# A change to a kernel

A Trainium2 kernel in raw Bass. Each change is traced through the code before it is run; then its result is given, and at the end why.

## The inputs

From the reference program:

~~~python
D_MODEL = 2048
BATCH = 1
SEQ = 256
DEPTH = 1
GRID_W = 64
CTX_LEN = 256
N_MIXERS = 3
N_LAYERS_A = (DEPTH + 2) // N_MIXERS
N_LAYERS_B = (DEPTH + 1) // N_MIXERS
N_LAYERS_C = DEPTH // N_MIXERS
NORM_EPS = 1e-6
ROPE_THETA = 10000.0
SSM_D_INNER = 2 * D_MODEL
SSM_HEAD_DIM = 64
SSM_HEADS = SSM_D_INNER // SSM_HEAD_DIM
SSM_STATE = 128
SSM_GROUPS = 8
SSM_CONV = 3
SSM_CHUNK = 128
SSM_CONV_DIM = SSM_D_INNER + 2 * SSM_GROUPS * SSM_STATE
SSM_IN_DIM = SSM_D_INNER + SSM_CONV_DIM + 2 * SSM_HEADS
HEAD_DIM = 128
WIN_HEADS = D_MODEL // HEAD_DIM
WIN_KV_HEADS = 4
WINDOW = 128
BLOCK = 128
DIFF_HEADS = D_MODEL // (2 * HEAD_DIM)
MOE_GROUPS = 4
MOE_EXPERTS_PER_GROUP = 8
MOE_EXPERTS = MOE_GROUPS * MOE_EXPERTS_PER_GROUP
MOE_TOP_K = 2
MOE_D_FF = D_MODEL // 4
MOE_BLOCK = 128
F32 = jnp.float32
kernel_name = "hybrid_ssd_swa_diffattn_hmoe_dit"
~~~

The reference program's inputs, by name, type and shape:

~~~text
x: float32 [1, 256, 2048]
c: float32 [1, 2048]
ctx: float32 [1, 256, 2048]
c_ctx: float32 [2048]
ada_w: float32 [1, 2048, 12288]
ada_b: float32 [1, 12288]
norm_g: float32 [1, 2, 2048]
ssm_w_in: float32 [1, 2048, 10368]
ssm_conv_w: float32 [1, 3, 6144]
ssm_conv_b: float32 [1, 6144]
ssm_a_log: float32 [1, 2, 64]
ssm_dt_bias: float32 [1, 2, 64]
ssm_d: float32 [1, 64]
ssm_norm_g: float32 [1, 4096]
ssm_w_out: float32 [1, 4096, 2048]
win_w_qkv: float32 [0, 2048, 3072]
win_q_g: float32 [0, 128]
win_k_g: float32 [0, 128]
win_sinks: float32 [0, 16]
win_w_out: float32 [0, 2048, 2048]
diff_w_qkv: float32 [0, 2048, 6144]
diff_q_g: float32 [0, 128]
diff_k_g: float32 [0, 128]
diff_lam: float32 [0, 4, 128]
diff_subln_g: float32 [0, 256]
diff_w_out: float32 [0, 2048, 2048]
moe_w_group: float32 [1, 2048, 4]
moe_b_group: float32 [1, 4]
moe_w_expert: float32 [1, 2048, 32]
moe_b_expert: float32 [1, 32]
moe_w_gate: float32 [1, 32, 2048, 512]
moe_w_up: float32 [1, 32, 2048, 512]
moe_w_down: float32 [1, 32, 512, 2048]
~~~

## The kernel

This version passes the check below. Parts that the changes do not touch are left out, as marked.

~~~python
from contextlib import ExitStack
import numpy as np
import concourse.bass as bass
from concourse import mybir
F32 = mybir.dt.float32
F32R = mybir.dt.float32r
I32 = mybir.dt.int32
U32 = mybir.dt.uint32
ALU = mybir.AluOpType
ACT = mybir.ActivationFunctionType
AX_X = mybir.AxisListType.X
P = 128
EPS = 1e-6
NEG = -1.0e30
CHUNKS = [("B", 0), ("C", 0), ("x", 0), ("z", 0), ("z", 1), ("x", 1), ("z", 2), ("z", 3), ("x", 2), ("x", 3)]
NCH = len(CHUNKS)
CONV_AT = {0: 0, 1: 1, 2: 2, 5: 3, 8: 4, 9: 5}
TURN_AT = {0: 0, 2: 1, 5: 2, 8: 3, 9: 4}
NCONV, NTURN = len(CONV_AT), len(TURN_AT)
TURN_BEFORE = {0: -1, 2: 1, 5: 0, 8: 2, 9: 3}
NADA = 8
ADA_STEP = {0: 0, 1: 1, 2: 2, 3: 3, 5: 4, 6: 5, 7: 6, 8: 7}
LOADS = [("w", 0)] + [t for n in range(NCH - 1) for t in [("w", n + 1)] + ([("a", ADA_STEP[n])] if n in ADA_STEP else [])]
RAW = 3
SLOTS = 64
def build(nc, t):
    D = t["x"].shape[2]
    L = t["x"].shape[1]
    LC = t["ctx"].shape[1]
    T = L + LC
    KC = D // P
    TT = L // P
    DI = t["ssm_norm_g"].shape[1]
    IC = DI // P
    HEADS = t["ssm_d"].shape[1]
    CD = t["ssm_conv_w"].shape[2]
    GN = (CD - DI) // 2
    GROUPS = GN // P
    R = HEADS // GROUPS
    GC = IC // GROUPS
# ... lines 41 to 45 left out
    ADA1 = 2 * KC
    ADA2 = 4 * KC
    NB1 = ADA1 // 4
    assert L == 256 and LC == 256 and R == 8 and GC == 4 and ADA2 == NADA * GROUPS and TT == 2
    FRONT = ADA1 + 1
    FSLOT = [0, 1, 2, 3, 4, 5, 6] * 2 + [7, 8, 3, 4, 5, 6, 7, 8, 3, 4, 5, 6, 7, 8, 4, 6, 7, 8, 4]
    FNTH = [FSLOT[:pos].count(FSLOT[pos]) for pos in range(len(FSLOT))]
    PRE = RAW * FSLOT.count(0)
    assert len(FSLOT) == FRONT and FSLOT.count(0) == FSLOT.count(1) == FSLOT.count(2)
    BLOCK_PAIRS = [(j, NB1 // 2 + j) for j in range(NB1 // 2)]
    A1_ORDER = [blk for pair in BLOCK_PAIRS for blk in pair]
    DT_POS = 4 * NB1 // 2
# ... lines 58 to 63 stand in the diff
    NQ = 4
    NT = 2 * NQ + FC
    WC = 3 * P
    w_in = t["ssm_w_in"][0].rearrange("(k p) n -> p k n", p=P)
# ... lines 68 to 74 stand in the diff
    Z0, X0, B0, C0, DT0 = 0, DI, 2 * DI, 2 * DI + GN, 2 * DI + 2 * GN
    def w_in_at(g, n):
        kind, c = CHUNKS[n]
        return {"z": Z0 + 512 * g + P * c, "x": X0 + 512 * g + P * c, "B": B0 + P * g, "C": C0 + P * g}[kind]
    def conv_col(g, n):
        kind, c = CHUNKS[n]
        return {"x": GC * g + c, "B": IC + g, "C": IC + GROUPS + g}[kind]
    with ExitStack() as ctx:
        def sb(name, shape, dt=F32):
            return ctx.enter_context(nc.sbuf_tensor(name, shape, dt))
        def sem(name):
            return ctx.enter_context(nc.semaphore(name))
        ident = sb("ident", [P, P])
        ones = sb("ones", [P, P])
# ... lines 89 to 93 left out
        adab = packs[:, 0, 0:96]
        g0col, g1col = packs[:, 1, 96:112], packs[:, 1, 112:128]
        ngcol = packs[:, 2, 96:128]
# ... lines 97 to 102 left out
        arow = sb("arow", [P, 512])
# ... lines 104 to 108 left out
        ssq = sb("ssq", [P, 8])
        rms = sb("rms", [P, 8])
        rstd = sb("rstd", [P, 8])
# ... lines 112 to 117 left out
        def at(name, kb, shape, dt=F32):
            size = int(np.prod(shape[1:])) * 4
            assert kb * KB + size <= ARENA, name
            return nc.alloc_sbuf_tensor_at(name, shape, dt, offset=base + int(kb * KB))
        hTh = at("hTh", 0, [P, KC, T], F32R)
        hTl = at("hTl", 32, [P, KC, T], F32R)
        raw = at("raw", 64, [P, RAW, D])
        whi = at("whi", 88, [P, 2, D], F32R)
        wlo = at("wlo", 104, [P, 2, D], F32R)
# ... lines 127 to 132 left out
        zs = at("zs", 164, [P, GC, L])
        dx = at("dx", 168, [P, GC, L])
        st = at("st", 172, [P, 2, 512])
        bT = at("bT", 176, [P, L])
        cT = at("cT", 177, [P, L])
# ... lines 138 to 147 stand in the diff
        prow = at("prow", 184, [P, 3, P])
        sqr0 = at("sqr0", 186, [P, D])
        dtw = at("dtw", 120, [P, 8, T])
# ... lines 151 to 168 stand in the diff
        iota_r = at("iota_r", 194, [P, RPAD])
        strict = at("strict", 193, [P, P])
        iota_e = at("iota_e", 51, [P, NE])
        rt = at("rt", 48, [P, TT, 11, NE])
        pick = at("pick", 186, [P, TT, 3, NE])
# ... lines 174 to 185 stand in the diff
        gsb = at("gsb", 28, [P, FF])
        gTb = at("gTb", 184, [P, L])
# ... lines 188 to 194 left out
        banks = [ctx.enter_context(nc.psum_tensor(f"bank{i}", [P, 512], F32)) for i in range(8)]
        TURN, CBK, STK = banks[3], banks[4], [banks[5], banks[4]]
# ... lines 197 to 203 stand in the diff
        s_x = [sem(f"s_xin{i}") for i in range(2)]
        s_fr = [sem(f"s_fr{i}") for i in range(6)]
        s_const = sem("s_const")
        s_raw = [sem(f"s_raw{i}") for i in range(RAW)]
# ... lines 208 to 210 left out
        s_mean = sem("s_mean")
# ... lines 212 to 217 left out
        s_ada = [sem(f"s_adaq{i}") for i in range(4)]
# ... lines 219 to 222 left out
        s_hi = sem("s_hi")
        s_lo = sem("s_lo")
        s_win = sem("s_win")
        s_wh = sem("s_wh")
        s_drain = sem("s_drain")
        s_cvA = sem("s_cvA")
        s_cvB = sem("s_cvB")
        s_th = sem("s_th")
        s_prod = sem("s_prod")
        s_T = sem("s_T")
        s_Tev = sem("s_Tev")
# ... lines 234 to 255 left out
        s_st = sem("s_st")
        s_stev = sem("s_stev")
# ... lines 258 to 263 stand in the diff
        s_azero = sem("s_azero")
        s_asum = sem("s_asum")
        s_adaev = sem("s_adaev")
        s_ads = sem("s_ads")
        s_yld = [sem(f"s_yld{i}") for i in range(GROUPS)]
# ... lines 269 to 283 stand in the diff
        s_h2 = sem("s_h2")
        s_h2h = sem("s_h2h")
# ... lines 286 to 323 left out
        def a_view(slot):
            return raw[:, slot, :].rearrange("p (k n) -> p k n", k=4)
# ... lines 326 to 333 left out
        def raw_of(pos):
            return pos % RAW
# ... lines 336 to 341 left out
        def _(sp):
            def front_load(pos):
                if pos == DT_POS:
                    src = w_in[:, :, DT0:DT0 + P]
                    dst = front_tile(pos).rearrange("p (k n) -> p k n", k=KC)
                else:
                    a = pos - (pos > DT_POS)
                    src = ada_tile(A1_ORDER[a // 4], a % 4)
                    dst = front_tile(pos).rearrange("p (k n) -> p k n", k=4)
# ... lines 351 to 369 left out
            def slot_free(g, pos, first):
# ... lines 371 to 377 left out
                if kind == "w":
                    sp.wait_ge(s_lo, NCH * bg + (n + 2))
                else:
                    for i in range(4):
                        sp.wait_ge(s_ada[i], NADA * bg + (ADA1 + n + 1))
            def group_loads(g, first=False):
                for pos, (kind, n) in enumerate(LOADS):
# ... lines 385 to 387 left out
                    if kind == "w" and CHUNKS[n] == ("z", 0):
                        src = w_in[:, :, bass.ds(g * 256 + g * 256, P)]
                    elif kind == "w":
                        src = w_in[:, :, bass.ds(w_in_at(g, n), P)]
                    else:
                        src = ada_tile(2 * g + (NB1 + n // 4), n % 4)
                    sp.dma_start(a_view(raw_of(pos)) if kind == "a" else w_view(raw, raw_of(pos)), src).then_inc(s_raw[raw_of(pos)], 16)
            group_loads(0, first=True)
            with sp.Fori(1, GROUPS) as g:
# ... lines 397 to 429 stand in the diff
                             src[e, :, QW * q:QW * q + QW, :].rearrange("o p c n -> (o p) c n")).then_inc(s_wt[j], 16)
# ... lines 431 to 437 stand in the diff
                if j == 6:
# ... lines 439 to 441 left out
                up_gate(slice(0, 1), j)
            sp.wait_ge(s_xg, KC)
            for f in range(FC):
                down(slice(0, 1), f)
# ... lines 446 to 459 left out
            for q in range(4 * TT):
                nb, tt = q % 4, q // 4
                sp.wait_ge(s_acc2, nblk * (4 * TT) + (4 + q + 1))
                sp.dma_start(t["out"][0, tt * P:(tt + 1) * P, nb * 512:nb * 512 + 512], x1[:, tt, nb * 512:nb * 512 + 512]).then_inc(s_out[q % 2], 16)
# ... lines 464 to 466 left out
        def _(pool):
            pool.memset(ident[:, :], 0.0).then_inc(s_const, 1)
            pool.memset(ones[:, :], 1.0).then_inc(s_const, 1)
# ... lines 470 to 476 left out
            pool.affine_select(out=tri_lo[:, :], in_=ones[:, :], compare_op=ALU.is_ge, fill=0.0, base=0,
# ... lines 478 to 480 left out
            for i in range(2):
                rows = slice(HEADS * i, HEADS * (i + 1))
                pool.dma_start(cum_d[rows, :], dtw[rows, 6, 0:L]).then_inc(s_yst[i], 16)
            for i in range(2):
                pool.wait_ge(s_yst[i], 16)
            def load_bc(s, hf):
                for d in range(2):
# ... lines 488 to 524 stand in the diff
                      allow_small_or_imprecise_dtypes=True).then_inc(s_iota, 1)
            pool.affine_select(out=strict[:, :], in_=ones[:, :], compare_op=ALU.is_gt, fill=0.0, base=0,
# ... lines 527 to 529 left out
        def _(act):
# ... lines 531 to 546 left out
            act.activation(cth[:, :, :], cvec[:, :, :], ACT.Tanh).then_inc(s_cvec, 1)
# ... lines 548 to 575 left out
            act.activation(whi[:, 0, :], front_tile(DT_POS), ACT.Copy).then_inc(s_hi, 1)
# ... lines 577 to 580 left out
            def conv_first(g, n):
                width = T if CHUNKS[n][0] in "Bx" else L
                act.wait_ge(s_win, NCH * g + (n + 2))
                if not (isinstance(g, int) and g == 0 and n < 2):
                    act.wait_ge(s_prod, NCH * g + (n - 1))
                col = conv_col(g, n)
                act.activation(cv[:, n % 2, 0:width], banks[(n + 1) % 2][:, 0:width], ACT.Identity,
                               scale=tapc[:, 1, bass.ds(col, 1)], bias=tapc[:, 3, bass.ds(col, 1)]).then_inc(s_cvA, 1)
# ... lines 589 to 591 left out
            act.activation(dtw[:, 1, :], dtw[:, 1, :], ACT.Exp, scale=-1.0).then_inc(s_dexp, 1)
# ... lines 593 to 597 left out
            act.activation(dtw[:, 3, :], dtw[:, 2, :], ACT.Ln).then_inc(s_dln, 1)
# ... lines 599 to 607 stand in the diff
                if n == 0:
                    act.activation(btok[:, :, :], TURN[:, 0:2 * P].rearrange("p (t n) -> p t n", t=2), ACT.Copy).then_inc(s_Tev, 1)
                else:
                    c = CHUNKS[n][1]
                    act.activation(xtok[:, :, P * c:P * c + P], TURN[:, :].rearrange("p (t n) -> p t n", t=4), ACT.Copy).then_inc(s_Tev, 1)
            def decays(s, hf):
# ... lines 614 to 617 left out
                if hf == 1:
                    for h in range(2):
                        act.wait_ge(s_y[h], GC * s + 2)
                act.activation(ce[:, :, :], bc[:, :, :], ACT.Exp).then_inc(s_ebc, 1)
            def steps(g, w, ssd):
                s = g - 1
                for n in range(NCH):
                    if w and n in (4, 9):
                        ada_row(g, n // 9)
                    if w and n + 1 < NCH and not (isinstance(g, int) and g == 0 and n < 2):
                        conv_hi(g, n + 1)
# ... lines 629 to 634 stand in the diff
                        tanh_of(g, n - 1)
                    if n == 0 and ssd:
                        tanh_of(s, NCH - 1)
                    if w and n in CONV_AT:
                        if not (isinstance(g, int) and g == 0 and n == 0):
                            conv_first(g, n)
                    if ssd and n == 0:
                        turn_store(s, 8)
                    if ssd and n == 1:
                        turn_store(s, 9)
                    if ssd and n == 2:
                        act.wait_ge(s_st, s + 1)
                        act.activation(st[:, 0, :], STK[0][:, :], ACT.Copy)
                        act.activation(st[:, 1, :], STK[1][:, :], ACT.Copy).then_inc(s_stev, 1)
                    if w and n in (2, 4, 7):
                        turn_store(g, {2: 0, 4: 2, 7: 5}[n])
            def ada_row(g, j):
                for i in range(4):
                    act.wait_ge(s_ada[i], NADA * g + (ADA1 + 4 * j + 4))
                if not (isinstance(g, int) and g == 0 and j == 0):
                    act.wait_ge(s_asum, 2 * g + j)
                act.activation(arow[:, :], ADAK[:, :], ACT.Copy).then_inc(s_adaev, 1)
            steps(0, True, False)
            with act.Fori(1, GROUPS - 1) as g:
# ... lines 659 to 677 stand in the diff
            act.activation(rms[:, 6:8], ssq[:, 4:6], ACT.Sqrt).then_inc(s_rms, 1)
            for k in range(1, KC, 2):
                act.wait_ge(s_h2t, k + 1)
                act.activation(h2T[:, k, :], banks[k % 2][:, 0:L], ACT.Copy).then_inc(s_h2tA, 1)
            for tt in range(TT):
                act.activation(h2h[:, tt, :], h2[:, tt, :], ACT.Copy).then_inc(s_h2h, 1)
# ... lines 684 to 690 left out
            for k in range(1, KC, 2):
                act.wait_ge(s_xg, k + 1)
                act.activation(xgT[:, k, 0:ROWS], banks[4 + k % 4][:, :], ACT.Copy).then_inc(s_xgA, 1)
            act.wait_ge(s_tab, 1)
            nblk = act.value_load(itab[0:1, 2 * P:2 * P + 1], min_val=2, max_val=P)
            def expert(b):
                for h in range(2):
                    act.wait_ge(s_gu[h], b * NQ + NQ)
                act.activation(gsb[:, :], banks[0][:, :], ACT.Copy).then_inc(s_gc, 1)
# ... lines 700 to 706 left out
        def _(dve):
# ... lines 708 to 757 left out
            def rest(k):
                dve.wait_ge(s_hh, k + 1)
                dve.tensor_tensor(hTl[:, k, :], xnT[:, k, :], hTh[:, k, :].bitcast(F32), ALU.subtract).then_inc(s_hl, 1)
# ... lines 761 to 766 left out
            def lo(m, slot, raw_tile, free=True):
                dve.wait_ge(s_hi, m + 1)
# ... lines 769 to 774 stand in the diff
            ada_rows(2)
# ... lines 776 to 778 left out
            conv_lo(0, 0)
# ... lines 780 to 783 left out
            dve.memset(ADAK[:, :], 0.0).then_inc(s_azero, 1)
            conv_lo(0, 1)
            def store(g, n):
                kind, c = CHUNKS[n]
                dve.wait_ge(s_th, NCH * g + (n + 1))
                if kind == "C":
                    if not (isinstance(g, int) and g == 0):
                        dve.wait_ge(s_cb, g)
                    dst, w = cT[:, :], L
# ... lines 793 to 803 stand in the diff
                    dve.wait_ge(s_prod, NCH * g + (n + 1))
                    dve.tensor_copy(bT[:, :], slx[:, n % 2, 0:L]).then_inc(s_bT, 1)
            def skip_term(g, n):
                c = CHUNKS[n][1]
                dve.wait_ge(s_prod, NCH * g + (n + 1))
                dve.tensor_scalar(dx[:, c, :], slx[:, n % 2, 0:L], dcol[:, bass.ds(GC * g + c, 1)], None, ALU.mult).then_inc(s_dx, 1)
            def differences(s, hf):
                i = 2 * s + (hf + 1)
                dve.wait_ge(s_bc, 32 * i)
                if hf == 1:
                    for h in range(2):
                        dve.wait_ge(s_y[h], GC * s + 2)
# ... lines 816 to 837 left out
            def scaled_x(s):
                dve.wait_ge(s_Tev, NTURN * s + NTURN)
# ... lines 840 to 849 left out
            def finish(s, c):
# ... lines 851 to 860 stand in the diff
                dve.tensor_tensor(cbm[:, 0, 0:P], c0[:, 0:P], tri_up[:, :], ALU.mult)
# ... lines 862 to 866 left out
            def drain(g, n):
                kind = CHUNKS[n][0]
                slot, bank = n % 2, banks[(n + 1) % 2]
                if kind == "z":
                    dve.wait_ge(s_win, NCH * g + (n + 2))
                    dve.tensor_scalar(cv[:, slot, 0:L], bank[:, 0:L], 0.5, None, ALU.mult).then_inc(s_drain, 1)
# ... lines 873 to 882 left out
                dve.scalar_tensor_tensor(o[:, :, 0:L - 1], u[:, :, 1:L], tapc[:, 2, bass.ds(col, 1)], o[:, :, 0:L - 1],
                                         ALU.mult, ALU.add).then_inc(s_drain, 1)
# ... lines 885 to 911 left out
            dve.tensor_tensor(dtw[:, WX, 0:LC], dtw[:, WX, 0:LC], dtw[:, SP_, L:T], ALU.mult).then_inc(s_dec, 1)
# ... lines 913 to 918 left out
            def steps(g, w, ssd):
                s = g - 1
# ... lines 921 to 928 stand in the diff
                        dve.tensor_copy(tokg[:, :, :, :], tokm[:, :, :, bass.ds(R * s, R)]).then_inc(s_tg, 1)
                        dve.wait_ge(s_prod, NCH * s + 2)
# ... lines 931 to 933 left out
                    if ssd and n == 4:
# ... lines 935 to 937 left out
                    if ssd and n == 7:
# ... lines 939 to 961 left out
                    if ssd and n == 1:
                        scaled_x(s)
            def ada_columns(g, j):
                dve.wait_ge(s_asum, 2 * g + (j + 1))
                col = packs[:, 0, bass.ds(GROUPS * g + (ADA1 + 4 * j), 4)]
                dve.tensor_tensor(col, ADAC[:, 8 * j:8 * j + 8:2], col, ALU.add).then_inc(s_ads, 1)
            dve.wait_ge(s_const, 6)
            steps(0, True, False)
            with dve.Fori(1, GROUPS - 1) as g:
# ... lines 971 to 1010 stand in the diff
            dve.reciprocal(rstd[:, 6:8], rms[:, 6:8]).then_inc(s_rstd, 1)
            dve.wait_ge(s_rstd, 3)
            for tt in range(TT):
                dve.scalar_tensor_tensor(h2[:, tt, :], x1[:, tt, :], rstd[:, 6 + tt:7 + tt], scale_b[:, :],
                                         ALU.mult, ALU.mult).then_inc(s_h2a, 1)
                dve.wait_ge(s_h2a, tt + 1)
                dve.tensor_tensor(h2[:, tt, :], h2[:, tt, :], shift_b[:, :], ALU.add).then_inc(s_h2, 1)
# ... lines 1018 to 1118 left out
            def add_rows(b, tt):
                for nb in range(4):
                    cols = slice(512 * nb, 512 * nb + 512)
# ... lines 1122 to 1157 left out
        def _(pe):
# ... lines 1159 to 1240 left out
            def turn(g, n):
                i = NTURN * g + TURN_AT[n]
                pe.wait_ge(s_prod, NCH * g + (n + 1))
                if not (isinstance(g, int) and g == 0 and n == 0):
                    pe.wait_ge(s_Tev, i)
                if n == 0:
                    tiles = [(0, L), (1, L + P)]
                else:
                    tiles = [(q, P * q) for q in range(4)]
                for q, a in tiles:
                    last = pe.transpose(TURN[:, P * q:P * q + P], slx[:, n % 2, a:a + P], ident[:, :])
                last.then_inc(s_T, 1)
# ... lines 1253 to 1282 left out
            def c_times_b(g):
                pe.wait_ge(s_bT, g + 1)
                pe.wait_ge(s_prod, NCH * g + 2)
                if isinstance(g, int) and g == 0:
                    pe.wait_ge(s_tokm, 1)
                else:
                    pe.wait_ge(s_stev, g)
# ... lines 1290 to 1292 left out
            def ada_tile_sum(g, j):
                pos = POS[("a", j)]
                pe.wait_ge(s_raw[raw_of(pos)], raw_count(group_raw(g), pos))
                if j % 4 == 0:
                    if isinstance(g, int) and g == 0 and j == 0:
                        pe.wait_ge(s_azero, 1)
                    else:
                        pe.wait_ge(s_ads, 2 * g + j // 4)
                for i in range(4):
                    pe.matmul(ADAK[32 * i:32 * i + 2, :], cvec[:, 4 * (j % 4) + i, :], a_view(raw_of(pos))[:, i, :],
                              start=(j % 4 == 0), stop=(j % 4 == 3), tile_position=(0, 32 * i)).then_inc(s_ada[i], 1)
            def ada_columns(g, j):
                pe.wait_ge(s_adaev, 2 * g + (j + 1))
# ... lines 1306 to 1314 stand in the diff
                        if isinstance(g, int) and g == 0 and n == 1:
                            pe.wait_ge(s_dtx, 1)
                        else:
                            pe.wait_ge(s_drain, NCH * g + (n - 1))
# ... lines 1319 to 1325 stand in the diff
                    if w and n in (2, 4, 7):
                        turn(g, {2: 0, 4: 2, 7: 5}[n])
                    if ssd and n in (3, 6):
# ... lines 1329 to 1336 left out
            steps(0, True, False)
            with pe.Fori(1, GROUPS - 1) as g:
# ... lines 1339 to 1368 stand in the diff
                    pe.wait_ge(s_h2tV if k % 2 == 0 else s_h2tA, k // 2)
                for tt in range(TT):
                    last = pe.transpose(banks[k % 2][:, P * tt:P * tt + P], h2[:, tt, P * k:P * k + P], ident[:, :])
# ... lines 1372 to 1472 left out
~~~

## The check

Each version is built for the chip and then run in the instruction-level simulator with its race detector on. The run must end, and the outputs must be finite and agree with the reference within bounds. A version can fail by a data race, a semaphore race, a deadlock, NaN or inf, wrong values, a read of memory that it has not written, or a refusal by the build. The simulator fills memory that was never written with NaN and refuses most reads of bytes that still belong to an earlier tile.

## Change 1, to the kernel above

~~~diff
--- before.py
+++ after.py
@@ -58,6 +58,11 @@
     SMALL = 9
     assert PRE % RAW == 0 and len(LOADS) % RAW == 0
     OUT0 = PRE + len(LOADS) * GROUPS
+    OTILES = [(nb, q) for nb in range(2) for q in range(GROUPS - 1)] + [(0, GROUPS - 1), (1, GROUPS - 1)]
+    OTILES += [(nb, q) for nb in range(2, 4) for q in range(GROUPS)]
+    NOT = len(OTILES)
+    OLAST = {nb: max(i for i, x in enumerate(OTILES) if x[0] == nb) for nb in range(4)}
+    M_END = 1 + NCH * GROUPS + NOT
     M_OUT = 1 + NCH * GROUPS
     HALF = R // 2
     QW = KC // 4
@@ -68,7 +73,7 @@
     ada_w = t["ada_w"][0].rearrange("(k p) n -> p k n", p=P)
     def ada_tile(blk, q):
         return ada_w[:, 4 * q:4 * q + 4, bass.ds(512 * blk, 512)]
-    w_out = t["ssm_w_out"][0].rearrange("(k p) n -> k p n", p=P)
+    w_out = t["ssm_w_out"][0].rearrange("(k p) n -> p k n", p=P)
     w_gate = t["moe_w_gate"][0].rearrange("e (p c) n -> e p c n", c=KC)
     w_up = t["moe_w_up"][0].rearrange("e (p c) n -> e p c n", c=KC)
     w_down = t["moe_w_down"][0].rearrange("e (f p) n -> e p f n", p=P)
@@ -138,10 +143,12 @@
         cT2 = at("cT2", 178, [P, L])
         btok = at("btok", 179, [P, TT, P])
         cv = at("cv", 180, [P, 2, T])
-        th = at("th", 184, [P, 2, T])
+        th = at("th", 184, [P, 2, L])
+        yhb = at("yhb", 186, [P, 2, L], F32R)
         slx = at("slx", 188, [P, 2, T])
         cbm = at("cbm", 192, [P, 2, WC])
         ybuf = at("ybuf", 195, [P, 2, L])
+        ylb = at("ylb", 195, [P, 2, L], F32R)
         xrows = at("xrows", 120, [P, 4, D])
         fr = [at(f"fr{i}", kb, [P, D]) for i, kb in enumerate((16, 24, 48, 56, 136, 144))]
         xnT = at("xnT", 152, [P, KC, T])
@@ -151,18 +158,17 @@
         a1rows = at("a1rows", 186, [P, 2, 512])
         cpad = at("cpad", 194, [P, KC, 32])
         drow = at("drow", 196, [P, HEADS])
-        yraw = at("yraw", 0, [P, IC, L])
-        yh = at("yh", 32, [P, IC, L], F32R)
-        yl = at("yl", 120, [P, IC, L], F32R)
+        yh = at("yh", 0, [P, IC, L], F32R)
+        yl = at("yl", 32, [P, IC, L], F32R)
         ysq = at("ysq", 152, [P, 2, L])
-        a2row = at("a2row", 154, [ADA2, P])
-        a2c = at("a2c", 156, [P, ADA2])
+        a2c = arow[:, 0:ADA2]
+        a2row = arow[0:ADA2, P:2 * P]
         gate_b = at("gate_b", 164, [P, D])
         scale_b = at("scale_b", 172, [P, D])
         shift_b = at("shift_b", 180, [P, D])
-        x1 = at("x1", 0, [P, TT, D])
-        h2 = at("h2", 16, [P, TT, D])
-        sqr1 = at("sqr1", 120, [P, D])
+        x1 = at("x1", 136, [P, TT, D])
+        h2 = at("h2", 120, [P, TT, D])
+        sqr1 = at("sqr1", 52, [P, D])
         h2T = at("h2T", 32, [P, KC, L])
         rw = at("rw", 188, [P, KC, NG + NE])
         rbias = at("rbias", 190.5, [P, NG + NE])
@@ -174,12 +180,12 @@
         rs = at("rs", 184, [P, 12, NE])
         ridx = at("ridx", 187, [P, TT, 2, 8], U32)
         onehot = at("onehot", 32, [P, TT, ROWS], F32R)
-        h2h = at("h2h", 120, [P, TT, D], F32R)
-        h2l = at("h2l", 136, [P, TT, D], F32R)
+        h2h = at("h2h", 0, [P, TT, D], F32R)
+        h2l = at("h2l", 16, [P, TT, D], F32R)
         tokdiag = at("tokdiag", 36, [P, TT, 4, P])
         tokrow = at("tokrow", 40, [P, 4, L])
         xgT = at("xgT", 52, [P, KC, RPAD])
-        wt = [at(f"wt{j}", kb, [P, D]) for j, kb in enumerate((88, 96, 104, 112, 152, 160, 168, 176, 120, 128, 136, 144))]
+        wt = [at(f"wt{j}", kb, [P, D]) for j, kb in enumerate((88, 96, 104, 112, 152, 160, 168, 176, 120, 128, 0, 8))]
         osb = at("osb", 16, [P, 2, 512])
         gate5_h = at("gate5_h", 24, [P, 2, 512])
         xe = at("xe", 44, [P, KC, SLOTS])
@@ -197,7 +203,8 @@
         ADAK = banks[2]
         ADAC = banks[2][:, 0:16]
         cum_d = nc.dram_tensor("cum_d", (P, L), F32, kind="Internal").ap()
-        y_d = nc.dram_tensor("y_d", (DI, L), F32, kind="Internal").ap()
+        yh_d = nc.dram_tensor("yh_d", (DI, L), F32, kind="Internal").ap()
+        yl_d = nc.dram_tensor("yl_d", (DI, L), F32, kind="Internal").ap()
         mod_d = nc.dram_tensor("mod_d", (ADA2, P), F32, kind="Internal").ap()
         s_pack = sem("s_pack")
         s_small = sem("s_small")
@@ -258,6 +265,8 @@
         s_y = [sem(f"s_y{h}") for h in range(2)]
         s_fin1 = sem("s_fin1")
         s_fin2 = sem("s_fin2")
+        s_fin3 = sem("s_fin3")
+        s_yout = sem("s_yout")
         s_yst = [sem(f"s_yst{i}") for i in range(2)]
         s_a1e = sem("s_a1e")
         s_a1T = sem("s_a1T")
@@ -269,15 +278,13 @@
         s_ysq = sem("s_ysq")
         s_yss = sem("s_yss")
         s_yt = sem("s_yt")
-        s_yh = sem("s_yh")
-        s_yl = sem("s_yl")
+        s_ysum = sem("s_ysum")
         s_a2 = sem("s_a2")
         s_a2T = sem("s_a2T")
         s_a2r = sem("s_a2r")
         s_mod = sem("s_mod")
         s_modb = sem("s_modb")
         s_xres = sem("s_xres")
-        s_wo = sem("s_wo")
         s_x1a = sem("s_x1a")
         s_x1 = sem("s_x1")
         s_h2a = sem("s_h2a")
@@ -397,33 +404,32 @@
                 group_loads(g)
             def y_load(g):
                 for i in range(2):
-                    sp.wait_ge(s_yst[i], 16 * 2 * (g + 1) + 16)
-                sp.dma_start(yraw[:, GC * g:GC * g + GC, :],
-                             y_d[512 * g:512 * g + 512, :].rearrange("(c p) t -> p c t", p=P)).then_inc(s_yld[g], 16)
-            sp.wait_ge(s_win, M_OUT)
-            for g in range(GROUPS - 1):
-                y_load(g)
-            for k in range(IC):
-                if k < RAW:
-                    bk, bn = LOADS[len(LOADS) - RAW + k]
+                    sp.wait_ge(s_yst[i], 16 * 4 * (g + 1) + 16)
+                for src, dst in ((yh_d, yh), (yl_d, yl)):
+                    sp.dma_start(dst[:, GC * g:GC * g + GC, :].bitcast(F32),
+                                 src[512 * g:512 * g + 512, :].rearrange("(c p) t -> p c t", p=P)).then_inc(s_yld[g], 16)
+            for i, (nb, q) in enumerate(OTILES):
+                if i < RAW:
+                    bk, bn = LOADS[len(LOADS) - RAW + i]
                     if bk == "w":
                         sp.wait_ge(s_lo, NCH * (GROUPS - 1) + bn + 2)
                     else:
-                        for i in range(4):
-                            sp.wait_ge(s_ada[i], NADA * (GROUPS - 1) + ADA1 + bn + 1)
+                        for c in range(4):
+                            sp.wait_ge(s_ada[c], NADA * (GROUPS - 1) + ADA1 + bn + 1)
                 else:
-                    sp.wait_ge(s_lo, M_OUT + k - RAW + 1)
-                sp.dma_start(raw[:, (OUT0 + k) % RAW, :], w_out[k]).then_inc(s_raw[(OUT0 + k) % RAW], 16)
-                if k == 2:
+                    sp.wait_ge(s_lo, M_OUT + i - RAW + 1)
+                sp.dma_start(a_view(raw_of(OUT0 + i)), w_out[:, 4 * q:4 * q + 4, 512 * nb:512 * nb + 512]).then_inc(s_raw[raw_of(OUT0 + i)], 16)
+                if i == RAW - 1:
+                    sp.wait_ge(s_win, M_OUT)
+                    for g in range(GROUPS - 1):
+                        y_load(g)
+                if i == OLAST[0] - 1:
                     y_load(GROUPS - 1)
-                    sp.wait_ge(s_fin2, IC)
+                    sp.dma_start(x1[:, :, :], t["x"][0].rearrange("(t p) d -> p t d", p=P)).then_inc(s_xres, 16)
                     sp.dma_start(rw[:, :, 0:NG], t["moe_w_group"][0].rearrange("(k p) n -> p k n", p=P)).then_inc(s_rwl, 16)
                     sp.dma_start(rw[:, :, NG:NG + NE], t["moe_w_expert"][0].rearrange("(k p) n -> p k n", p=P)).then_inc(s_rwl, 16)
                     sp.dma_start(rbias[:, 0:NG], t["moe_b_group"][0].partition_broadcast(P)).then_inc(s_rwl, 16)
                     sp.dma_start(rbias[:, NG:NG + NE], t["moe_b_expert"][0].partition_broadcast(P)).then_inc(s_rwl, 16)
-            sp.wait_ge(s_yl, IC)
-            sp.wait_ge(s_yss, IC)
-            sp.dma_start(x1[:, :, :], t["x"][0].rearrange("(t p) d -> p t d", p=P)).then_inc(s_xres, 16)
             def up_gate(e, j):
                 src, q = (w_gate, w_up)[j % 2], j // 2
                 sp.dma_start(wt[j][:, :].rearrange("p (c n) -> p c n", c=QW),
@@ -431,7 +437,7 @@
             def down(e, f):
                 sp.dma_start(wt[2 * NQ + f][:, :], w_down[e, :, f:f + 1, :].rearrange("o p f n -> (o p) (f n)")
                              ).then_inc(s_wt[2 * NQ + f], 16)
-            sp.wait_ge(s_wo, IC)
+            sp.wait_ge(s_win, M_END)
             for j in range(2 * NQ):
                 if j == 4:
                     sp.wait_ge(s_x1, 4 * TT)
@@ -488,37 +494,46 @@
                     src = cum_d[bass.ds(R * s + (d * HEADS + HALF * hf), HALF), :].rearrange("a b -> (a b)").partition_broadcast(P)
                     dst = bc[:, d * HALF:(d + 1) * HALF, :].rearrange("p a b -> p (a b)")
                     pool.dma_start(dst, src).then_inc(s_bc, 16)
-            def group_io(s):
+            def bc_other_half(s):
                 pool.wait_ge(s_seg, 2 * s + 1)
                 pool.wait_ge(s_ebc, 2 * s + 1)
                 load_bc(s, 1)
+            def y_stores(s):
                 for c in range(GC):
-                    pool.wait_ge(s_fin2, GC * s + c + 1)
-                    pool.dma_start(y_d[bass.ds(512 * s + P * c, P), :], ybuf[:, c % 2, :]).then_inc(s_yst[c % 2], 16)
+                    pool.wait_ge(s_yout, GC * s + c + 1)
+                    pool.dma_start(yh_d[bass.ds(512 * s + P * c, P), :], yhb[:, c % 2, :].bitcast(F32)).then_inc(s_yst[c % 2], 16)
+                    pool.dma_start(yl_d[bass.ds(512 * s + P * c, P), :], ylb[:, c % 2, :].bitcast(F32)).then_inc(s_yst[c % 2], 16)
             load_bc(0, 0)
             with pool.Fori(0, GROUPS - 1) as s:
-                group_io(s)
+                bc_other_half(s)
+                y_stores(s)
                 pool.wait_ge(s_seg, 2 * s + 2)
                 pool.wait_ge(s_ebc, 2 * s + 2)
                 load_bc(s + 1, 0)
-            group_io(GROUPS - 1)
+            bc_other_half(GROUPS - 1)
             pool.wait_ge(s_a2r, 1)
             pool.dma_start(mod_d[:, :], a2row[:, :]).then_inc(s_mod, 16)
+            y_stores(GROUPS - 1)
             pool.wait_ge(s_mod, 16)
-            pool.wait_ge(s_fin2, IC)
+            for i in range(2):
+                pool.wait_ge(s_yst[i], 16 * 4 * GROUPS + 16)
             for i, dst in enumerate((gate_b, shift_b, scale_b)):
                 pool.dma_start(dst[:, :], mod_d[KC * i:KC * i + KC, :].rearrange("a b -> (a b)").partition_broadcast(P)).then_inc(s_modb, 16)
             for k in range(IC):
                 if k % GC == 0:
-                    pool.wait_ge(s_yld[k // GC], 16)
+                    pool.wait_ge(s_yld[k // GC], 32)
+                if k > 0:
+                    pool.wait_ge(s_yss, k)
+                yk = ysq[:, 1 if k == 0 else 0, :]
+                pool.tensor_tensor(yk, yh[:, k, :].bitcast(F32), yl[:, k, :].bitcast(F32), ALU.add).then_inc(s_ysum, 1)
+                pool.wait_ge(s_ysum, k + 1)
                 if k == 0:
-                    pool.tensor_tensor(ysq[:, 1, :], yraw[:, 0, :], yraw[:, 0, :], ALU.mult).then_inc(s_yss, 1)
+                    pool.tensor_tensor(yk, yk, yk, ALU.mult).then_inc(s_yss, 1)
                     continue
-                pool.wait_ge(s_yss, k)
-                pool.tensor_tensor(ysq[:, 0, :], yraw[:, k, :], yraw[:, k, :], ALU.mult).then_inc(s_ysq, 1)
+                pool.tensor_tensor(yk, yk, yk, ALU.mult).then_inc(s_ysq, 1)
                 pool.wait_ge(s_ysq, k)
                 pool.tensor_tensor(ysq[:, 1, :], ysq[:, 1, :], ysq[:, 0, :], ALU.add).then_inc(s_yss, 1)
-            pool.wait_ge(s_wo, IC)
+            pool.wait_ge(s_win, M_END)
             pool.iota(iota_r[:, :], pattern=[[1, RPAD]], base=0, channel_multiplier=0,
                       allow_small_or_imprecise_dtypes=True).then_inc(s_iota, 1)
             pool.iota(iota_e[:, :], pattern=[[1, NE]], base=0, channel_multiplier=0,
@@ -599,9 +614,22 @@
             act.wait_ge(s_cumr, 1)
             act.activation(dtw[:, 7, 0:LC], dtw[:, 6, L:T], ACT.Exp, scale=-1.0, bias=tot[:, 0:1]).then_inc(s_dw, 1)
             def tanh_of(g, n):
-                w = T if CHUNKS[n][0] in "Bx" else L
                 act.wait_ge(s_drain, NCH * g + (n + 1))
-                act.activation(th[:, n % 2, 0:w], cv[:, n % 2, 0:w], ACT.Tanh).then_inc(s_th, 1)
+                if CHUNKS[n][0] in "Bx":
+                    if not (isinstance(g, int) and (g == 0 and TURN_BEFORE[n] <= 0)):
+                        act.wait_ge(s_T, NTURN * g + TURN_BEFORE[n])
+                    act.activation(slx[:, n % 2, :], cv[:, n % 2, :], ACT.Tanh).then_inc(s_th, 1)
+                else:
+                    act.activation(th[:, n % 2, :], cv[:, n % 2, 0:L], ACT.Tanh).then_inc(s_th, 1)
+            def out_hi(i):
+                nb, q = OTILES[i]
+                m = M_OUT + i
+                act.wait_ge(s_raw[raw_of(OUT0 + i)], 16 * ((OUT0 + i) // RAW + 1))
+                act.wait_ge(s_wh, m - 1)
+                for j in range(4):
+                    last = act.activation(whi[:, m % 2, 512 * j:512 * j + 512], raw[:, raw_of(OUT0 + i), 512 * j:512 * j + 512], ACT.Copy,
+                                          scale=ngcol[:, 4 * q + j:4 * q + j + 1])
+                last.then_inc(s_hi, 1)
             def turn_store(g, n):
                 i = TURN_AT[n]
                 act.wait_ge(s_T, NTURN * g + (i + 1))
@@ -629,6 +657,10 @@
                     if w and n + 1 == NCH:
                         if not (isinstance(g, int) and g == GROUPS - 1):
                             conv_hi(g + 1, 0)
+                        else:
+                            out_hi(0)
+                    if not w:
+                        out_hi(n + 1)
                     if ssd and n in (0, 4):
                         decays(s, n // 4)
                     if n > 0 and w:
@@ -659,19 +691,12 @@
                 steps(g, True, True)
             steps(GROUPS - 1, True, True)
             steps(GROUPS, False, True)
-            for k in range(IC):
-                if k % GC == 0:
-                    act.wait_ge(s_yld[k // GC], 16)
-                act.activation(yh[:, k, :], yraw[:, k, :], ACT.Copy, scale=ngcol[:, k:k + 1]).then_inc(s_yh, 1)
-                m = M_OUT + k
-                act.wait_ge(s_raw[(OUT0 + k) % RAW], 16 * ((OUT0 + k) // RAW + 1))
-                if k >= 2:
-                    act.wait_ge(s_wo, k - 1)
-                act.activation(whi[:, m % 2, :], raw[:, (OUT0 + k) % RAW, :], ACT.Copy).then_inc(s_hi, 1)
+            for i in range(NCH + 1, NOT):
+                out_hi(i)
             act.wait_ge(s_mean, 2)
             act.activation(rms[:, 4:6], ssq[:, 0:2], ACT.Sqrt).then_inc(s_rms, 1)
             for tt in range(TT):
-                act.wait_ge(s_x1, 4 * (tt + 1))
+                act.wait_ge(s_x1, 7 + tt)
                 act.wait_ge(s_ssq, 4 + tt)
                 act.activation(sqr1[:, :], x1[:, tt, :], ACT.Square, accum_out=ssq[:, 2 + tt:3 + tt]).then_inc(s_ssq, 1)
             act.wait_ge(s_mean, 3)
@@ -769,6 +794,16 @@
                 if free:
                     dve.wait_ge(s_win, m - 1)
                 dve.tensor_tensor(wlo[:, slot, :], raw_tile, whi[:, slot, :].bitcast(F32), ALU.subtract).then_inc(s_lo, 1)
+            def out_lo(i):
+                nb, q = OTILES[i]
+                m = M_OUT + i
+                dve.wait_ge(s_hi, m + 1)
+                dve.wait_ge(s_win, m - 1)
+                for j in range(4):
+                    cols = slice(512 * j, 512 * j + 512)
+                    last = dve.scalar_tensor_tensor(wlo[:, m % 2, cols], raw[:, raw_of(OUT0 + i), cols], ngcol[:, 4 * q + j:4 * q + j + 1],
+                                                    whi[:, m % 2, cols].bitcast(F32), ALU.mult, ALU.subtract)
+                last.then_inc(s_lo, 1)
             def conv_lo(g, n):
                 lo(NCH * g + (n + 1), (n + 1) % 2, raw[:, raw_of(POS[("w", n)]), :],
                    free=not (isinstance(g, int) and g == 0 and n == 0))
@@ -793,11 +828,9 @@
                 elif kind == "z":
                     dst, w = zs[:, c, :], L
                 else:
-                    i = NTURN * g + TURN_BEFORE[n]
-                    if not (isinstance(g, int) and (g == 0 and TURN_BEFORE[n] <= 0)):
-                        dve.wait_ge(s_T, i)
                     dst, w = slx[:, n % 2, :], T
-                dve.scalar_tensor_tensor(dst, th[:, n % 2, 0:w], 1.0, cv[:, n % 2, 0:w], ALU.add, ALU.mult).then_inc(s_prod, 1)
+                src = dst if kind in "Bx" else th[:, n % 2, :]
+                dve.scalar_tensor_tensor(dst, src, 1.0, cv[:, n % 2, 0:w], ALU.add, ALU.mult).then_inc(s_prod, 1)
                 if kind == "B":
                     if not (isinstance(g, int) and g == 0):
                         dve.wait_ge(s_cb, g)
@@ -851,10 +884,14 @@
                 for h in range(2):
                     dve.wait_ge(s_y[h], GC * s + (c + 1))
                 dve.wait_ge(s_dx, GC * s + (c + 1))
-                dve.wait_ge(s_yst[c % 2], 32 * s + (16 * (c // 2) + 16))
+                dve.wait_ge(s_yst[c % 2], 64 * s + (32 * (c // 2) + 16))
                 dve.tensor_tensor(ybuf[:, c % 2, :], banks[6 + c % 2][:, 0:L], dx[:, c, :], ALU.add).then_inc(s_fin1, 1)
                 dve.wait_ge(s_fin1, GC * s + (c + 1))
                 dve.tensor_tensor(ybuf[:, c % 2, :], ybuf[:, c % 2, :], zs[:, c, :], ALU.mult).then_inc(s_fin2, 1)
+                dve.wait_ge(s_fin2, GC * s + (c + 1))
+                dve.tensor_copy(yhb[:, c % 2, :], ybuf[:, c % 2, :]).then_inc(s_fin3, 1)
+                dve.wait_ge(s_fin3, GC * s + (c + 1))
+                dve.tensor_tensor(ylb[:, c % 2, :], ybuf[:, c % 2, :], yhb[:, c % 2, :].bitcast(F32), ALU.subtract).then_inc(s_yout, 1)
             def masked(g):
                 dve.wait_ge(s_cb, g + 1)
                 c0, c1 = CBK[:, 0:L], CBK[:, L:2 * L]
@@ -921,8 +958,21 @@
                 for n in range(NCH):
                     if w and n + 1 < NCH and not (isinstance(g, int) and g == 0 and n < 2):
                         conv_lo(g, n + 1)
-                    if w and n + 1 == NCH and not (isinstance(g, int) and g == GROUPS - 1):
-                        conv_lo(g + 1, 0)
+                    if w and n + 1 == NCH:
+                        if not (isinstance(g, int) and g == GROUPS - 1):
+                            conv_lo(g + 1, 0)
+                        else:
+                            out_lo(0)
+                    if not w:
+                        out_lo(n + 1)
+                    if not w and n == 1:
+                        dve.wait_ge(s_ads, 2 * GROUPS)
+                        dve.tensor_copy(a2c, adab[:, ADA1:ADA1 + ADA2]).then_inc(s_a2, 1)
+                        dve.wait_ge(s_a2, 1)
+                        dve.scalar_tensor_tensor(a2c[:, 2 * KC:3 * KC], a2c[:, 2 * KC:3 * KC], 1.0, g1col, ALU.add, ALU.mult).then_inc(s_a2, 1)
+                    if not w and n == 3:
+                        dve.wait_ge(s_a2T, 1)
+                        dve.tensor_copy(a2row, ADAK[0:ADA2, 0:P]).then_inc(s_a2r, 1)
                     if w and n == 5:
                         ada_columns(g, 0)
                     if ssd and n == 0:
@@ -971,40 +1021,36 @@
                 steps(g, True, True)
             steps(GROUPS - 1, True, True)
             steps(GROUPS, False, True)
-            dve.wait_ge(s_ads, 2 * GROUPS)
-            dve.tensor_copy(a2c[:, :], adab[:, ADA1:ADA1 + ADA2]).then_inc(s_a2, 1)
-            dve.wait_ge(s_a2, 1)
-            dve.scalar_tensor_tensor(a2c[:, 2 * KC:3 * KC], a2c[:, 2 * KC:3 * KC], 1.0, g1col, ALU.add, ALU.mult).then_inc(s_a2, 1)
-            dve.wait_ge(s_a2T, 1)
-            dve.tensor_copy(a2row[:, :], banks[3][0:ADA2, 0:P]).then_inc(s_a2r, 1)
-            for k in range(IC):
-                dve.wait_ge(s_yh, k + 1)
-                dve.scalar_tensor_tensor(yl[:, k, :], yraw[:, k, :], ngcol[:, k:k + 1], yh[:, k, :].bitcast(F32),
-                                         ALU.mult, ALU.subtract).then_inc(s_yl, 1)
-                m = M_OUT + k
-                dve.wait_ge(s_hi, m + 1)
-                if k >= 2:
-                    dve.wait_ge(s_wo, k - 1)
-                dve.tensor_tensor(wlo[:, m % 2, :], raw[:, (OUT0 + k) % RAW, :], whi[:, m % 2, :].bitcast(F32),
-                                  ALU.subtract).then_inc(s_lo, 1)
-            dve.wait_ge(s_wo, IC)
-            dve.wait_ge(s_modb, 48)
-            dve.wait_ge(s_yss, IC)
-            for q in range(8):
-                tt, nb = q // 4, slice(q % 4 * 512, q % 4 * 512 + 512)
-                dve.tensor_tensor(h2[:, tt, nb], banks[q][:, :], gate_b[:, nb], ALU.mult).then_inc(s_x1a, 1)
-                if q == 3:
-                    dve.wait_ge(s_yt, 1)
-                    dve.tensor_scalar(ssq[:, 0:2], banks[0][:, 0:2], 1.0 / DI, EPS, ALU.mult, ALU.add).then_inc(s_mean, 1)
+            def leave(nb):
+                dve.wait_ge(s_win, M_OUT + OLAST[nb] + 1)
+                for tt in range(TT):
+                    dve.tensor_tensor(h2[:, tt, 512 * nb:512 * nb + 512], banks[2 * nb + tt][:, :], gate_b[:, 512 * nb:512 * nb + 512],
+                                      ALU.mult).then_inc(s_x1a, 1)
+            def residual(nb, tt):
+                cols = slice(512 * nb, 512 * nb + 512)
+                dve.scalar_tensor_tensor(x1[:, tt, cols], h2[:, tt, cols], rstd[:, 4 + tt:5 + tt], x1[:, tt, cols],
+                                         ALU.mult, ALU.add).then_inc(s_x1, 1)
+            for i in range(NCH + 1, NOT):
+                out_lo(i)
+                if i == OLAST[0] + 2:
+                    dve.wait_ge(s_modb, 48)
+                for nb in range(3):
+                    if i == OLAST[nb] + 2:
+                        leave(nb)
+            dve.wait_ge(s_yt, 1)
+            dve.tensor_scalar(ssq[:, 0:2], banks[0][:, 0:2], 1.0 / DI, EPS, ALU.mult, ALU.add).then_inc(s_mean, 1)
             dve.wait_ge(s_rms, 2)
             dve.reciprocal(rstd[:, 4:6], rms[:, 4:6]).then_inc(s_rstd, 1)
             dve.wait_ge(s_rstd, 2)
+            dve.wait_ge(s_x1a, 6)
+            dve.wait_ge(s_xres, 16)
+            for tt in range(TT):
+                for nb in range(3):
+                    residual(nb, tt)
+            leave(3)
             dve.wait_ge(s_x1a, 8)
-            dve.wait_ge(s_xres, 16)
-            for q in range(8):
-                tt, nb = q // 4, slice(q % 4 * 512, q % 4 * 512 + 512)
-                dve.scalar_tensor_tensor(x1[:, tt, nb], h2[:, tt, nb], rstd[:, 4 + tt:5 + tt], x1[:, tt, nb],
-                                         ALU.mult, ALU.add).then_inc(s_x1, 1)
+            for tt in range(TT):
+                residual(3, tt)
             dve.wait_ge(s_ssq, 6)
             dve.tensor_scalar(ssq[:, 4:6], ssq[:, 2:4], 1.0 / D, EPS, ALU.mult, ALU.add).then_inc(s_mean, 1)
             dve.wait_ge(s_rms, 3)
@@ -1306,9 +1352,35 @@
                 for i in range(4):
                     last = pe.matmul(ADAC[:, 8 * j + 2 * i:8 * j + 2 * i + 2], arow[:, P * i:P * i + P], sel[:, :], start=True, stop=True)
                 last.then_inc(s_asum, 1)
+            def out_tile(i):
+                nb, q = OTILES[i]
+                m = M_OUT + i
+                if q == 0:
+                    pe.wait_ge((s_drain, s_a2r, s_stev, s_fin1)[nb], (NCH * GROUPS, 1, GROUPS, IC)[nb])
+                if q == 0 and nb == 1:
+                    pe.wait_ge(s_Tev, NTURN * GROUPS)
+                pe.wait_ge(s_yld[q], 32)
+                pe.wait_ge(s_hi, m + 1)
+                for a, ring in ((yh, whi), (yl, whi), (yh, wlo)):
+                    if ring is wlo:
+                        last.then_inc(s_wh, 1)
+                        pe.wait_ge(s_lo, m + 1)
+                    for j in range(4):
+                        for tt in range(TT):
+                            last = pe.matmul(banks[2 * nb + tt][:, :], a[:, 4 * q + j, P * tt:P * tt + P], ring[:, m % 2, 512 * j:512 * j + 512],
+                                             start=(q == 0 and j == 0 and a is yh and ring is whi),
+                                             stop=(q == GROUPS - 1 and j == 3 and ring is wlo))
+                last.then_inc(s_win, 1)
             def steps(g, w, ssd):
                 s = g - 1
                 for n in range(NCH):
+                    if not w and n == 0:
+                        turn(s, 8)
+                    if not w:
+                        out_tile(n)
+                    if not w and n == 2:
+                        pe.wait_ge(s_a2, 2)
+                        pe.transpose(ADAK[0:ADA2, 0:P], a2c, ident[:, :]).then_inc(s_a2T, 1)
                     if w and not (isinstance(g, int) and g == 0 and n == 0):
                         m = NCH * g + (n + 1)
                         pe.wait_ge(s_hi, m + 1)
@@ -1319,7 +1391,7 @@
                         project(banks[(n + 1) % 2], (n + 1) % 2, T if CHUNKS[n][0] in "Bx" else L, s_win, m)
                         if isinstance(g, int) and g == 0 and n == 2:
                             dt_turn()
-                    if ssd and n in (0, 1):
+                    if ssd and (n == 1 or (n == 0 and w)):
                         turn(s, (8, 9)[n])
                     if ssd and n == 2:
                         states(s)
@@ -1339,30 +1411,14 @@
                 steps(g, True, True)
             steps(GROUPS - 1, True, True)
             steps(GROUPS, False, True)
-            pe.wait_ge(s_Tev, NTURN * GROUPS)
-            pe.wait_ge(s_a2, 2)
-            pe.transpose(banks[3][0:ADA2, 0:P], a2c[:, :], ident[:, :]).then_inc(s_a2T, 1)
-            pe.wait_ge(s_stev, GROUPS)
-            pe.wait_ge(s_a2r, 1)
-            pe.wait_ge(s_fin1, IC)
-            for k in range(IC):
-                m = M_OUT + k
-                for ys_, seen, ring in ((yh, s_yh, whi), (yl, s_yl, whi), (yh, s_lo, wlo)):
-                    if ring is wlo:
-                        pe.wait_ge(s_lo, m + 1)
-                    else:
-                        pe.wait_ge(seen, k + 1)
-                        pe.wait_ge(s_hi, m + 1)
+            for i in range(NCH, NOT):
+                out_tile(i)
+                if i == NOT - 3:
+                    pe.wait_ge(s_yss, IC)
+                    pe.wait_ge(s_x1a, 2)
                     for tt in range(TT):
-                        for nb in range(4):
-                            last = pe.matmul(banks[4 * tt + nb][:, :], ys_[:, k, P * tt:P * tt + P], ring[:, m % 2, 512 * nb:512 * nb + 512],
-                                             start=(k == 0 and ys_ is yh and ring is whi), stop=(k == IC - 1 and ring is wlo))
-                last.then_inc(s_wo, 1)
-            pe.wait_ge(s_yss, IC)
-            pe.wait_ge(s_x1a, 1)
-            for tt in range(TT):
-                last = pe.matmul(banks[0][:, tt:tt + 1], ysq[:, 1, P * tt:P * tt + P], ones[:, 0:1], start=True, stop=True)
-            last.then_inc(s_yt, 1)
+                        last = pe.matmul(banks[0][:, tt:tt + 1], ysq[:, 1, P * tt:P * tt + P], ones[:, 0:1], start=True, stop=True)
+                    last.then_inc(s_yt, 1)
             pe.wait_ge(s_h2, TT)
             for k in range(KC):
                 if k >= 2:
~~~

### Trace

1. Hunks in order.
 - Constants: `OTILES` (32 tiles), `OLAST`, `M_END`; `w_out` becomes `p k n`.
 - Memory: `th` shrinks to [P,2,L]; `yhb` at 186; `ylb` at 195 over `ybuf`; `yh` 0..32, `yl` 32..64; `a2c`/`a2row` inside `arow`; `x1` 136, `h2` 120, `sqr1` 52, `h2h` 0, `h2l` 16, `wt[10]`/`wt[11]` at 0 and 8.
 - DRAM `yh_d`, `yl_d`; semaphores `s_fin3`, `s_yout`, `s_ysum` come; `s_yh`, `s_yl`, `s_wo` go.
 - SP: tile loads, two loads per group of y, early `x1` load.
 - Pool: two stores per chunk, `mod_d` earlier, y rebuilt as a sum.
 - ACT: tanh of B/x goes into `slx`; `out_hi`. DVE: `out_lo`, split y, `leave`, `residual`. PE: `out_tile` inside the last `steps`.

2. Tile order. nb 0 takes i 0..6 and 14, nb 1 takes 7..13 and 15, nb 2 takes 16..23, nb 3 takes 24..31. So `OLAST` is 14, 15, 23, 31. M_OUT = 81 and M_END = 113. Projections leave `s_win` at 81, and 32 tiles add one each: 113. The final waits on `M_END` are met exactly.

3. Raw ring. `LOADS` has 18 entries, the last three being a6, w9, a7. OUT0 is a multiple of 3, so i 0..2 reuse precisely those slots. They wait `s_ada` 95, `s_lo` 81, `s_ada` 96, which are the last uses. From i = 3, `s_lo >= M_OUT + i - 2` means `out_lo(i-3)` is done; it itself waited `s_hi`, so both readers have finished. `s_raw` counts agree with `(OUT0 + i) // RAW + 1`.

4. whi/wlo ring. `out_hi(i)` waits `s_wh >= m-1`: tile m-2 is past its whi products. `out_lo` waits `s_win >= m-1`: tile m-2 is finished with wlo, and `s_hi >= m+1`. For i = 0 these are 80 and 82; i = 16 gives 96 for `s_win`; i = 31 gives 111. In `out_tile`, the increment of `s_wh` lands on the last yl product, before the wlo pass. No slot is rewritten early.

5. Arithmetic. Could the gain be lost? whi = round(w * ng), wlo = w * ng - whi, with `ngcol[:, 4*q+j]` for row block 4q+j, and y is now unscaled. The product is yh·whi + yl·whi + yh·wlo as before. The view `w_out[:, 4q:4q+4, 512nb:...]` has shape 128x4x512, matching `a_view`. The start flag falls once per bank, at q 0, j 0, first ring; q 0 precedes q 7 for every nb.

6. PSUM. nb uses banks 2nb and 2nb+1. Banks 0,1: `s_drain` 80 covers the last projection drains. Banks 2,3: `s_a2r` 1 follows the DVE read of ADAK, and `s_Tev` 40 covers TURN. Banks 4,5: `s_stev` 8 covers the state copies. Banks 6,7: `s_fin1` 32. The statistic matmul into bank 0 at i = 29 waits `s_x1a` 2, so bank 0 has been read out; the Trainium skill's PSUM page says `first_mm` clears the bank's bits only, which harms no open group there.

7. y stores. `finish` computes `ybuf`, waits `s_fin2`, copies to `yhb`, waits `s_fin3`, subtracts in place into the same bytes. Input and output coincide element for element, and the 2-input op has no two-port mode. `s_yst[i]` starts at 16, takes 64 per group. `finish` waits 64s + 32(c//2) + 16: 16 at the first, 48 for c = 2, 496 for s = 7, c = 2. Each equals everything issued so far on that semaphore, so a later DMA cannot fill an earlier count. `y_load(g)` waits 64(g+1)+16, the count that group g's stores bring it to, and each `s_yld` gets 32 from two loads, waited as 32.

8. Destination of those loads. yh/yl cover hTh/hTl, whose readers end at `s_win` 81; SP waits `M_OUT` before `y_load(0)`. `y_load(7)` at i = 13 waits 528; then `x1` overwrites 136..152. All of group 7's y has been formed by then, so its SSD operands are dead. Pool's gate/shift/scale loads wait the same 528.

9. Tanh into `slx`. Does ACT overwrite something live? Transposes: n = 0 waits 5g-1 (chunk 8 of g-1), n = 2 waits 5g+1, n = 5 waits 5g, n = 8 waits 5g+2, n = 9 waits 5g+3; each is the former occupant of the slot. DVE readers (`bT` copy, `skip_term`) are covered by `s_drain` if issued before that drain on the in-order DVE. For chunk 0 against `skip_term(g-1, 8)`, the call site is left out; that ordering stays unconfirmed. C and z keep `th`, width L, so its halving fits.

10. Deadlock in `steps(8)`. PE n = 0: `turn(7,8)`, then tile 0, which needs y_load(0), `s_hi`, `s_lo`; ACT and DVE produced tile 0 in `steps(7)` n = 9. At n = 1 DVE needs `s_win` 82 for `out_lo(2)`, i.e. tile 0. It then forms a2c, PE transposes at n = 2, DVE reads at n = 3, Pool proceeds to stores. `load_bc(7, 1)` is issued before Pool waits `s_a2r`, so the n = 4 differences are not starved. SP's `y_load(6)` needs group 6 only. `s_ads` 16 at DVE n = 1 needs the second column add of group 7; its call is not printed, and PE's next-group wait on 2g shows it belongs by the turn of the group.

11. a2 in `arow`. `s_ads` 16 implies the PE sums that read `arow` are done. Columns 0..63 and 128..255 are disjoint; Pool's read of `a2row` waits `s_a2r`.

12. Pool sum. k = 0 writes slot 1, ysum 1, square, yss 1. k = 1: wait yss 1, slot 0, ysum 2, ysq 1, add, yss 2. k = 31 ends at yss 32, which PE waits for. The waits between dependent Pool ops are all present.

13. Tail. `residual` emits 6, then nb 3 gives 7 for tt 0 and 8 for tt 1; ACT waits 7 + tt. `leave(0)` at DVE i = 16 waits `s_modb` 48, so 120..136 and `gate_b` are ready. `sqr1` at 52 follows all reads of yl. `h2h`/`h2l` replace yh after `s_h2`; `wt[8..11]` load after `s_xg` KC, when h2h/h2l are consumed. `osb`, `gate5_h` and `gsb` lie over h2l; when `gate5_h` is loaded is left out.

14. Weighing. No printed line shows a failure. The riskiest new access is ACT's tanh write into `slx`; the line `act.wait_ge(s_T, NTURN * g + TURN_BEFORE[n])` together with the `s_drain` wait closes its printed part. Two hidden placements (the skip term of chunk 8, the load of `gate5_h`) leave a race possible. The forecast is that the version passes.

Verdict before the run: it passes the check (chance of passing: 75 in 100).

### Result

The version failed with a data race.

~~~text
RaceCondition: Single-core race (core 0)
WRITE(whi_52) without proper synchronization with prior op READ(whi_52) which is DVE instruction #963, but this WRITE is only synchronized with DVE instructions through #962.
Prior Instruction I-3010 : DVE TensorScalarPtr wait:S[s_win]>=83 out=[dt.float32r@wlo_53_set:[[4096, 128], [1, 512]]] in=[dt.float32@raw_51_set:[[6144, 128], [1, 512]], dt.float32@packs_set+364:[[384, 128], [1, 1]], dt.float32@whi_52_set:[[4096, 128], [1, 512]]] op0=AluOpType.mult reverse0=False op1=AluOpType.subtract reverse1=False apply_transpose=False is_tensor_scalar_addr=False is_scalar_tensor_tensor=True is_tensor_tensor_scan=False negate_second_output=False 
Current Instruction I-1750 : ACT Activation wait:S[s_wh]>=85 out=[dt.float32r@whi_52_set:[[4096, 128], [1, 512]]] in=[dt.float32@raw_51_set+4096:[[6144, 128], [1, 512]], 0, dt.float32@packs_set+372:[[384, 128], [1, 1]], 0] func=ActivationFunctionType.Copy 
~~~

## Trying a fix

The WRITE is ACT's `out_hi(5)`: m = 86, so it waits `s_wh` 85, and `packs_set+372` is ngcol column 20. The prior READ is DVE's `out_lo(3)`: m = 84, wait `s_win` 83, column 12. Both use whi slot 0. PE increments `s_wh` for tile 84 before its wait on `s_lo`, so 85 shows PE's whi reads finished, not DVE's. The raw load for tile 5 waited `s_lo` 84, which covers only `out_lo(2)`. `out_hi(3)` and `out_hi(4)` are shielded by the earlier `turn_store` and `s_st` waits, which follow full tiles. The change replaced the old `s_wo` wait, which followed the wlo pass. A repair must order DVE's read of tile m-2: `s_lo >= m-1`. Moving the `s_wh` increment would give up its early release. No other printed ring shows this slip.

~~~diff
--- before.py
+++ after.py
@@ -627,4 +627,5 @@
                 act.wait_ge(s_raw[raw_of(OUT0 + i)], 16 * ((OUT0 + i) // RAW + 1))
                 act.wait_ge(s_wh, m - 1)
+                act.wait_ge(s_lo, m - 1)
                 for j in range(4):
                     last = act.activation(whi[:, m % 2, 512 * j:512 * j + 512], raw[:, raw_of(OUT0 + i), 512 * j:512 * j + 512], ACT.Copy,
~~~

Tile m-2 brings `s_lo` to m-1, so `out_hi(5)` now waits for 85, the last subtraction of `out_lo(3)`. Every later tile is covered alike. Tile 0 waits 80, met by the projection tile of chunk 8. No cycle arises: `out_lo(i-2)` stands two steps earlier in DVE's order and needs only `s_hi` m-1 and `s_win` m-3. The remaining risk is a fault in the tail or an overlay with a left-out line that this race hid. Chance of passing: 77 in 100.

The patched version failed with a data race.

~~~text
RaceCondition: Single-core race (core 0)
WRITE(sqr1_96) without proper synchronization with prior op WRITE(xgT_112) which is Pool instruction #213, but this WRITE is only synchronized with Pool instructions through #209.
Prior Instruction I-1124 :  PL Memset out=[dt.float32@xgT_112_set+512:[[9216, 128], [576, 16], [1, 64]]] mode=Const constant=0  update:S[s_iota]++1
Current Instruction I-1952 : ACT Activation wait:S[s_ssq]>=4 out=[dt.float32@sqr1_96_set:[[2048, 128], [1, 2048]], dt.float32@ssq_set+2:[[8, 128], [1, 1]]] in=[dt.float32@x1_94_set:[[4096, 128], [1, 2048]], 0, 1, 0] func=ActivationFunctionType.Square  update:S[s_ssq]++1
~~~

### A second try, on top of the first

The whi race is gone; the first cause held, and a fault it hid now shows. Pool's instruction 213 is a memset in a left-out line: `xgT` from element 512, 64 columns of 576 in each of 16 rows. `xgT` spans 52 to 88, so these are its padding. ACT's write is the `Square` into `sqr1`, which the change moved from 120 to 52, onto the first 3.6 rows. Pool needs only `s_win` `M_END`, likely 113, before it. ACT's chain reaches Pool only through `s_yss`, instruction 209. A wait on `s_iota` would not do: the squares would then spoil the zeros. `sqr1` needs other bytes. 120 to 128 is `h2[:, 0, :]`, whose last reader, `residual(3, 0)`, is counted by `s_x1` 7. DVE rewrites it only after `s_ssq` 6.

~~~diff
--- before.py
+++ after.py
@@ -169,5 +169,5 @@
         x1 = at("x1", 136, [P, TT, D])
         h2 = at("h2", 120, [P, TT, D])
-        sqr1 = at("sqr1", 52, [P, D])
+        sqr1 = at("sqr1", 120, [P, D])
         h2T = at("h2T", 32, [P, KC, L])
         rw = at("rw", 188, [P, KC, NG + NE])
~~~

`sqr1` then meets only the dead first half of `h2`. `residual(3, 1)` may run beside the first square, but it reads 128 to 136. The second square waits `s_x1` 8 and ends before `s_rstd` 3 lets DVE refill `h2`. No count or space total changes. What remains is the later tail: `gate5_h` and `osb` now lie over `h2l` instead of the old `h2`, and their first writes stand in left-out lines. Chance of passing: 75 in 100.

The patched version passed the check.

The runs bear out both mends: the first hunk alone removed the `whi` race, and the second, on top of it, passed; the patched version was not run on a chip. Each cures its fault. `s_wh` still comes before the wlo pass, and `sqr1` is back at its old address. That the squares would spoil needed zeros guesses at left-out readers of `xgT`. Delaying the memset past `s_ssq` 6 would likely serve too.

## Why change 1 failed

The first deciding rule comes from the code and the message: the rewrite of a slot must be ordered after the last read of every other engine that reads it, by its own wait or by one that implies it. The architecture page of the Trainium skill says engines run in parallel and synchronize only through semaphores. A late DVE on a chip could therefore subtract the `whi` of the tile two later and get a wrong `wlo`. This was not run on a chip.

The second rule: where two tiles share bytes, a write to those bytes in one must be ordered against the accesses to those bytes in the other, and so that neither spoils a value still wanted. Before the change `sqr1` shared no byte with `xgT`, so Pool was free to fill the padding as soon as the output products were done.

The trace in hindsight. Step 4 went wrong. It concluded "No slot is rewritten early" after treating PE as the only reader of `whi`, although step 5 itself writes wlo = w * ng - whi. The operand `whi[:, m % 2, cols].bitcast(F32)` in `out_lo` names the second reader. The step even noted that `s_wh` comes before the wlo pass.

Step 3 held `s_lo >= M_OUT + i - 2`, one tile short of what the whi slot needs. The removed ACT line `act.wait_ge(s_wo, k - 1)` was never traced.

Step 13 checked `sqr1` at 52 only against the earlier tile there, `yl`. It did not ask about the later one, `xgT`, whose printed address is also 52. The memset itself is left out, so the overlap could be seen but the race could not be settled.

Step 14 therefore ranked the tanh write as the riskiest access and wrongly said that no printed line shows a failure.

To carry over. When a change moves a slot's release signal earlier, from the end of a tile's work to a point inside it, list every engine that reads the slot. Then check that the new wait, or another one by count, covers each reader's last use. When it moves a tile to a new address, check the tiles that come there afterwards as well as those that were there before.
